# A change to a kernel

A Trainium2 kernel in raw Bass. Each change is traced through the code before it is run; then its result is given, and at the end why.

## The inputs

From the reference program:

~~~python
D_MODEL = 1024
BATCH = 1
SEQ = 256
DEPTH = 2
A_HEADS = 4
A_KEY_DIM = 128
A_VAL_DIM = 128
A_KEY_WIDTH = A_HEADS * A_KEY_DIM
A_WIDTH = A_HEADS * A_VAL_DIM
HGRN_CHUNK = 64
B_WIDTH = D_MODEL - A_WIDTH
B_BLOCKS = 8
B_BLOCK_DIM = B_WIDTH // B_BLOCKS
B_CONV = 4
RG_C = 8.0
C_HEADS = 16
C_HEAD_DIM = D_MODEL // C_HEADS
Q_BLOCK = 128
D_FF = 2816
FFN_CONV = 3
EPS = 1e-6
N_EVEN = (DEPTH + 1) // 2
N_ODD = DEPTH // 2
EVEN_SIZES = (A_KEY_WIDTH, A_KEY_WIDTH, A_WIDTH, A_WIDTH, B_WIDTH, B_WIDTH)
EVEN_IN = sum(EVEN_SIZES)
ODD_SIZES = (D_MODEL, D_MODEL, D_MODEL, C_HEADS)
ODD_IN = sum(ODD_SIZES)
N_MIXERS = 2
N_EVEN_2 = (DEPTH + 1) // 2
N_ODD_2 = DEPTH // 2
MLA_HEADS = 16
QK_NOPE = 64
QK_ROPE = 32
V_DIM = 64
Q_LORA = 384
KV_LORA = 256
MLA_IN = Q_LORA + KV_LORA + QK_ROPE
ROPE_THETA = 10000.0
NEG_INF = -1e30
S5_GROUP = 16
S5_GROUPS = D_MODEL // S5_GROUP
S5_STATE = 64
DT_MIN = 0.001
DT_MAX = 0.1
N_EXPERTS = 8
TOP_K = 2
D_FF_EXPERT = 3584
def setup_inputs(seed=0):
    out = dict(first_inputs(seed))
    for name, value in second_inputs(seed + 1).items():
        if name != "x":
            out[name + "_2"] = value
    return out
def setup_inputs(seed=0):
    import zlib
    import numpy as np
    out = dict(_drawn_inputs(seed))
    spreads = {}
    factors = {'hgrn_lb_logits': 4.924,
     'rg_ba': 8.0,
     'rg_bx': 8.0,
     'ffn_conv_b': 3.364,
     'mix_norm_2': 2.893,
     'mla_q_norm_2': 8.0,
     'mla_kv_norm_2': 5.224,
     's5_lambda_re_2': 64.0,
     's5_lambda_im_2': 26.824,
     's5_log_dt_2': 39.2,
     's5_b_re_2': 59.384,
     's5_b_im_2': 50.248,
     's5_c_re_2': 29.936,
     's5_c_im_2': 51.24,
     'ffn_norm_2': 3.825}
    for name, (base, spread) in spreads.items():
        noise = np.random.default_rng([zlib.crc32(name.encode()), seed]).standard_normal(out[name].shape)
        drawn = base * np.exp(spread * noise) if base else spread * noise
        out[name] = __import__('jax').numpy.asarray(drawn.astype(out[name].dtype))
    for name, factor in factors.items():
        out[name] = (out[name] * factor).astype(out[name].dtype)
    return out
~~~

## The kernel

This version passes the check below. Parts that the changes do not touch are left out, as marked.

~~~python
from contextlib import ExitStack
import numpy as np
import concourse.bass as bass
from concourse import mybir
P = 128
T = 256
D = 1024
KD = D // P
HEADS = 16
HD = D // HEADS
ROPE = 32
EPS = 1e-6
# ... lines 13 to 31 left out
RING = 4
# ... lines 33 to 36 left out
CAP = 88
# ... lines 38 to 44 left out
TURN_B = float(np.float32(np.floor((2 * np.pi - TURN_A) * 2.0**21) / 2.0**21))
TURN_C = float(np.float32(2 * np.pi - TURN_A - TURN_B))
INV_TURN = float(np.float32(1 / (2 * np.pi)))
# ... lines 48 to 59 left out
        per = UNIT_TILES if k == KD else tiles
# ... lines 61 to 128 left out
    def wait(self, n=None):
        self.eng.wait_ge(self.sem, self.n if n is None else n)
def build_program(nc, a):
    ctx = ExitStack()
    with ctx:
# ... lines 134 to 156 left out
        tiny = sb("tiny", [P, 24, 8])
        idx = sb("idx", [P, 2, 8], mybir.dt.uint32)
        col = sb("col", [P, 32])
        crowded = sb("crowded", [P, 1], mybir.dt.int32)
        pos_i = sb("pos_i", [1, T], mybir.dt.int32)
        rows_in = nc.dram_tensor("rows_in", (EXPERTS * T, D), F32, kind="Internal").ap()
        rows_out = nc.dram_tensor("rows_out", ((EXPERTS + 2) * CAP, D), F32, kind="Internal").ap()
# ... lines 164 to 168 left out
        before = cst[:, CST["before"]:CST["before"] + P]
# ... lines 170 to 194 left out
        def y_sum(d):
            return ps[:, d // 5, d % 5 * CAP:d % 5 * CAP + CAP]
        def pair(f, k):
            return ps[:, 4 + f % 2 * 2 + k, 0:T]
        def gate_up(f, k):
            return ps[:, 4 + f % 2, k * CAP:(k + 1) * CAP]
# ... lines 201 to 206 left out
        slot_free = sem("slot_free")
# ... lines 208 to 229 left out
        act_own, dve_own = sem("act_own"), sem("dve_own")
# ... lines 231 to 249 left out
        moe_free = sem("moe_free")
# ... lines 251 to 310 left out
        xg = part(12, 3)[:, 0:KD * CAP].rearrange("p (a n) -> p a n", a=KD)
        first_picks = [part(i)[:, 0:2 * CAP].rearrange("p (g n) -> p g n", g=2) for i in (22, 23)]
        ye = part(18, 4)[0:CAP]
        weighted = part(17)[:, 0:2 * CAP].rearrange("p (g n) -> p g n", g=2)
        place = part(23)[0:CAP]
        ysum = part(26, 3)[:, 0:KD * CAP].rearrange("p (a n) -> p a n", a=KD)
# ... lines 317 to 332 left out
        (LMAX, LD0, LD1, LD2, LSUM, LREC, LB, OML, SPA, SPE, SPL, SPM, SP4, SP8, LG0, LG1, MX0, MX1,
         IX0, IX1, CB0, CB1, GA, GB) = range(24)
        scale_of = {"fox": 1.0, "mla": float(np.float32((HD + ROPE) ** -0.5))}
# ... lines 336 to 349 left out
        xl = lead[0][0:CAP, 2 * D:3 * D]
# ... lines 351 to 353 left out
        no_rows = mixT[0:CAP, 0:4].rearrange("p a n -> p (a n)")
        block = ctx.enter_context(nc.Block())
        @block.sync
        def _(sp):
# ... lines 358 to 374 left out
                    with sp.Fori(0, fours) as i:
                        for u in range(SLOTS):
                            load(u, i * SLOTS + u)
                for u in range(fours * SLOTS, len(sizes)):
                    if name == "even_in" and u == 0:
                        continue
                    load(u, u)
                    if name == "ffn2" and u == SLOTS - 1:
                        sp.wait_ge(x_ready, 6 * KD)
                        sp.dma_start(cT, a["s5_cT"]).then_inc(s5_loaded, 16)
                        sp.dma_start(bexp, a["s5_b"]).then_inc(s5_loaded, 16)
                    if name == "even_in" and u == 1:
                        for dst, small in ((rgw[:, :, :, :], "rgw"), (wf[:, :, :], "wf"),
                                           (wr[:, :, :], "wr"), (pos_i[:, :], "positions")):
                            sp.dma_start(dst, a[small]).then_inc(late_loaded, 16)
            def left(s):
                return SLOTS + max(n for n in range(len(LOADED)) if n % SLOTS == s) + 1
            def load_up(h, unit):
                sp.dma_start(ups[h], a["w_moe"][bass.ds(unit, 1), :, 0:UP].rearrange(
                                 "o p n -> p (o n)")).then_inc(moe_up_loaded[h], 16)
            def load_down(h, unit):
                sp.dma_start(downs[h], a["w_moe"][bass.ds(unit, 1), :, UP:UP + DOWN].rearrange(
                                 "o p n -> p (o n)")).then_inc(moe_down_loaded[h], 16)
            for h in range(RING):
                for s in lead_slots[0:1 if h < 3 else 2]:
                    sp.wait_ge(slot_free, left(s))
                sp.dma_start(lead_ups[h], a["w_moe"][h, :, 0:UP]
                             ).then_inc(slot_loaded[lead_slots[h // 3]], 16)
            for h in range(RING):
                sp.dma_start(lead_downs[h], a["w_moe"][h, :, UP:UP + DOWN]
                             ).then_inc(slot_loaded[lead_slots[1]], 16)
            for h in range(RING):
                for s in ring_slots[0:1 if h < 3 else 2]:
                    sp.wait_ge(slot_free, left(s))
                load_up(h, RING + h)
            for h in range(RING):
                load_down(h, RING + h)
            last = EXPERTS * FE_TILES // RING - 1
            sp.wait_ge(up_ready, 2 * (FT0["moe"] + RING) + 2)
            load_up(0, 2 * RING)
            with sp.Fori(2, last) as i:
                for h in range(RING):
                    sp.wait_ge(up_ready, i * (2 * RING) + (2 * (FT0["moe"] + h - RING) + 4))
                    load_up((h + 1) % RING, i * RING + (h + 1))
                    sp.wait_ge(moe_free, i * RING + h + 1)
                    load_down(h, i * RING + h)
            for h in range(RING):
                if h + 1 < RING:
                    sp.wait_ge(up_ready, 2 * (FT0["moe"] + (last - 1) * RING + h) + 4)
                    load_up(h + 1, last * RING + h + 1)
                sp.wait_ge(moe_free, last * RING + h + 1)
                load_down(h, last * RING + h)
            for g in range(2):
                sp.wait_ge(out_taken, 2 * (g + 1))
                sp.dma_start(a["out"][g], proj[:, 0:8].rearrange("p a n -> p (a n)")[
                    :, g * D:(g + 1) * D]).then_inc(out_stored, 16)
            sp.wait_ge(out_stored, 32)
        @block.gpsimd
        def _(pool):
            pool.memset(ones[:, :], 1.0).then_inc(cleared, 1)
            pool.memset(xbp[:, :, 0:3], 0.0).then_inc(cleared, 1)
            pool.memset(no_rows, 0.0).then_inc(cleared, 1)
            pool.wait_ge(late_loaded, 16 * 4)
            pool.wait_ge(cleared, 3)
            for e in range(EXPERTS):
                pool.dma_start(rows_in[e * T:e * T + CAP, :], no_rows).then_inc(mo["scattered"], 16)
            for e in range(EXPERTS - 1, EXPERTS + 2):
                pool.dma_start(rows_out[e * CAP:(e + 1) * CAP, :], no_rows
                               ).then_inc(mo["scattered"], 16)
            pool.wait_ge(hg["scopied"], 2)
            pool.affine_select(out=sc, in_=sc, pattern=[[0, 16], [1, CHUNK]], base=0,
                               channel_multiplier=-1, compare_op=ALU.is_ge, fill=0.0
                               ).then_inc(hg["masked"], 1)
            pool.wait_ge(mix_ready, KD)
            for b in (0, 2):
                pool.tensor_copy(mask3[:, b * P:(b + 1) * P], mask).then_inc(at["maskmade"], 1)
            pool.memset(mask3[:, P:2 * P], 0.0).then_inc(at["maskmade"], 1)
            def load(e):
                if e > 2:
                    pool.wait_ge(mo["loaded"], 16 * (e - 2))
                pool.dma_start(xl, rows_in[e * T:e * T + CAP, :]).then_inc(mo["loaded"], 16)
            pool.wait_ge(mo["scattered"], ZEROED)
            pool.wait_ge(mo["rows"], 3)
            for n in range(4):
                pool.indirect_dma_start(
                    out=rows_in, out_offset=bass.IndirectOffsetOnAxis(ap=slot_row[:, n:n + 1], axis=0),
                    in_=hrow[:, n // 2], in_offset=None).then_inc(mo["scattered"], 16)
            pool.wait_ge(mo["scattered"], ZEROED + 16 * 4)
            pool.wait_ge(moe_free, RING + RING)
            load(2)
            for e in range(EXPERTS - 1):
                if e + 3 < EXPERTS:
                    pool.wait_ge(mo["gathered"], 2 * (e + 3))
                    load(e + 3)
                pool.wait_ge(mo["yeready"], 2 * e + 2)
                pool.dma_start(rows_out[e * CAP:(e + 1) * CAP, :], ye).then_inc(mo["ystored"], 16)
            pool.wait_ge(mo["ystored"], 16 * (EXPERTS - 1))
            for n in range(4):
                pool.indirect_dma_start(
                    out=returned[:, n], out_offset=None, in_=rows_out,
                    in_offset=bass.IndirectOffsetOnAxis(ap=back_row[:, n:n + 1], axis=0)
                    ).then_inc(mo["returned"], 16)
            pool.wait_ge(mo["returned"], 16 * 4)
        @block.scalar
        def _(act):
            own = Order(act, act_own)
            def squares(name, src, ready, first, at_=0):
                for c in range(dict(NORMS)[name]):
                    act.wait_ge(ready, first + c + 1)
                    act.activation(sq[:, at_ + c], src[:, c], ACT.Square).then_inc(sq_ready, 1)
            def root(name):
                n = NORM_NO[name]
                act.wait_ge(sum_ready, n + 1)
                if n:
                    act.wait_ge(rstd_ready, n)
                act.activation(rms[:, :], sum_of(name), ACT.Sqrt, bias=EPS,
                               scale=1.0 / (P * dict(NORMS)[name])).then_inc(rms_ready, 1)
            def pre_norm(name):
                squares(name, xT, x_ready, (X_VERSION[name] - 1) * KD)
                root(name)
            def late_norm(name, gain, i0, table=None):
                for c in range(KD):
                    act.wait_ge(x_ready, (X_VERSION[name] - 1) * KD + c + 1)
                    act.activation(hT[:, c], xT[:, c], ACT.Copy, scale=v(gain, i0 + c)
                                   ).then_inc(h_ready, 1)
                    act.activation(sq[:, c], xT[:, c], ACT.Square).then_inc(sq_ready, 1)
                root(name)
                if table:
                    act.activation(stat[:, 0, 0:1], ones[:, 0:1], table)
            def take(phase, i, dst, func=ACT.Copy, **kw):
                n = TILE0[phase] + i
                act.wait_ge(tile_ready, n + 1)
                src = (ps[:, 2 + n % 2, 0:T] if phase == "s5_in" else
                       glu_tile(i) if phase == "s5_glu" else
                       even_tile(i) if phase == "even_in" else work(n))
                act.activation(dst, src, func, **kw).then_inc(tile_taken, 1)
            def post_linear_norm(phase, name):
                for i in range(KD + 1):
                    if i < KD:
                        take(phase, i, yT[:, i])
                    if i:
                        act.wait_ge(tile_taken, TILE0[phase] + i)
                        act.activation(sq[:, i - 1], yT[:, i - 1], ACT.Square).then_inc(sq_ready, 1)
                root(name)
            def post_ffn_norm(no, name):
                for i in range(KD):
                    act.wait_ge(acc_ready, no * KD + i // 2 * 2 + 2)
                    act.activation(sq[:, i], acc(i), ACT.Square).then_inc(sq_ready, 1)
                root(name)
            def hgrn_rglru():
                def gates(j):
                    for k, (dst, bias) in enumerate(((gr_, "rg_ba"), (gi_, "rg_bx"))):
                        act.wait_ge(rg["product"], j // 2 * 4 + 4)
                        act.activation(dst[:, j], gate(j, k), ACT.Sigmoid, bias=v(bias, j)
                                       ).then_inc(rg["gates"], 1)
                def outputs(b):
                    act.wait_ge(hg["out"], b + 1)
                    act.activation(oo[:, b * 512:(b + 1) * 512], ps[:, 2 + b, :], ACT.Copy
                                   ).then_inc(hg["outtaken"], 1)
                    act.activation(sq[:, 2 * b:2 * b + 2].rearrange("p a n -> p (a n)"),
                                   ps[:, 2 + b, :], ACT.Square).then_inc(hg["outtaken"], 1)
                for i in range(4):
                    take("even_in", i, proj[:, 4 + i], ACT.Sigmoid)
                take("even_in", 4, proj[:, 8])
                act.wait_ge(hg["forget"], 4)
                act.activation(lf, proj[:, 4:8].rearrange("p a n -> p (a n)"), ACT.Ln
                               ).then_inc(hg["logf"], 1)
                take("even_in", 5, proj[:, 9])
                take("even_in", 6, proj[:, 10])
                act.wait_ge(hg["bcum"], 4)
                act.activation(eb, bc, ACT.Exp).then_inc(hg["exps"], 1)
                act.activation(en, bc, ACT.Exp, scale=-1.0).then_inc(hg["exps"], 1)
# ... lines 547 to 709 left out
            def s5_parameters(k):
# ... lines 711 to 718 left out
                act.activation(s5p[:, COS], s5p[:, ABS], ACT.Sin, scale=-1.0,
                               bias=float(np.pi / 2)).then_inc(s5["trig"], 1)
            def mla():
# ... lines 722 to 729 left out
                act.activation(cos, mag_, ACT.Sin, scale=-1.0, bias=float(np.pi / 2)
# ... lines 731 to 746 left out
            def s5_mixer():
# ... lines 748 to 755 left out
                def sincos(q):
# ... lines 757 to 761 left out
                    act.activation(scs[q % 2], scs[q % 2], ACT.Sin, scale=-TWO_PI_SAFE,
                                   bias=float(np.pi / 2)).then_inc(s5["sincos"], 1)
# ... lines 764 to 816 left out
            def experts_gathered():
                with act.Fori(0, EXPERTS * FE_TILES // 4) as i:
                    for j in range(4):
                        n = i * 4 + (FT0["moe"] + j)
                        act.wait_ge(up_ready, 2 * n + 2)
                        act.activation(gbuf[j][:, 0:CAP], gate_up(j, 0), ACT.Silu
                                       ).then_inc(gate_act, 1)
            def experts():
                act.wait_ge(mo["flag"], 1)
                with act.If(act.value_load(crowded[0:1, 0:1], min_val=0, max_val=1) == 1):
# ... lines 827 to 837 left out
                with act.Else():
                    experts_gathered()
                    act.activation(stat[:, 0, 0:1], ones[:, 0:1], ACT.Sqrt)
                    act.wait_ge(moe_free, RING + EXPERTS * FE_TILES)
                    act.activation(ysum[:, 5:8], ps[:, 1, 0:3 * CAP].rearrange("p (a n) -> p a n", a=3),
# ... lines 843 to 845 left out
                    act.activation(ye[:, 512:1024], ps[0:CAP, 3, :], ACT.Copy
# ... lines 847 to 911 left out
        def _(pe):
# ... lines 913 to 946 left out
            def linear(phase, src, ready, first, some=None, ring=WORK, bank0=4):
                tiles, k = LINEAR[phase]
                per = UNIT_TILES if k == KD else tiles
                for i in some or range(tiles):
# ... lines 951 to 962 left out
                    if i % per == per - 1 or i == tiles - 1:
                        pe.wait_ge(tile_ready, n + 1)
                        pe.sem_inc(slot_free, 1)
# ... lines 966 to 976 left out
            def feed_forward(phase):
# ... lines 978 to 1026 left out
                pe.sem_inc(slot_free, 1)
            def dense_seven(phase):
# ... lines 1029 to 1097 left out
                pe.sem_inc(slot_free, 1)
            def hgrn_rglru():
                tiles = LINEAR["even_in"][0]
                def project(i):
# ... lines 1102 to 1115 left out
                    if i % UNIT_TILES == UNIT_TILES - 1 or i == tiles - 1:
                        pe.wait_ge(tile_ready, i + 1)
                        pe.sem_inc(slot_free, 1)
# ... lines 1119 to 1265 left out
            def values(phase, src, k, n0):
                units = len(phase_units(phase))
                for half in range(2):
# ... lines 1269 to 1277 left out
                    if units == 2 or half == 1:
                        pe.wait_ge(at["vtile"], n0 + 2 * half + 2)
                        pe.sem_inc(slot_free, 1)
# ... lines 1281 to 1341 left out
            def s5_mixer():
# ... lines 1343 to 1376 left out
                def glu(i, chunks):
# ... lines 1378 to 1389 left out
                    if chunks[-1] == KD - 1:
                        m.then_inc(tile_ready, 1)
                        if i % UNIT_TILES == UNIT_TILES - 1 or i == 2 * KD - 1:
                            pe.wait_ge(tile_ready, n + 1)
                            pe.sem_inc(slot_free, 1)
# ... lines 1395 to 1486 left out
            def experts_dense():
                pe.sem_inc(mo["gathered"], 2 * EXPERTS)
# ... lines 1489 to 1509 left out
                def expert(e, first):
# ... lines 1511 to 1518 left out
                    def down(f):
# ... lines 1520 to 1524 left out
                        m.then_inc(moe_free, 1)
# ... lines 1526 to 1533 left out
                pe.wait_ge(moe_free, RING + EXPERTS * FE_TILES)
                pe.sem_inc(acc_ready, KD)
# ... lines 1536 to 1541 left out
            def experts_gathered():
                def gather(e):
                    pe.wait_ge(mo["pick"], 2 * e + 2)
                    for b in range(2):
                        for k in range(4):
                            c = 4 * b + k
                            for g in range(2):
                                for s in range(0, P, STRIP):
                                    m = pe.matmul(ps[s:s + STRIP, 2 * e + b, k * CAP:(k + 1) * CAP],
# ... lines 1551 to 1554 left out
                def turn_rows(loads):
                    pe.wait_ge(mo["loaded"], loads)
                    for b in range(2):
                        for k in range(4):
                            for s in range(0, P, STRIP):
                                o = (4 * b + k) * P + s
                                m = pe.matmul(ps[s:s + STRIP, 2 + b, k * CAP:(k + 1) * CAP],
                                              xl[:, o:o + STRIP], ident[0:CAP, 0:CAP],
                                              start=True, stop=True, skip_group_check=True)
                        m.then_inc(mo["gathered"], 1)
                def turn_sums(copies, bank0=6):
                    pe.wait_ge(mo["yetaken"], copies)
                    for d in range(KD):
                        m = pe.transpose(ps[0:CAP, bank0 + d // 4, d % 4 * P:d % 4 * P + P],
# ... lines 1569 to 1571 left out
                def turn_place():
                    pe.wait_ge(mo["weighted"], 2)
                    for g in range(2):
                        m = pe.transpose(ps[0:CAP, 2, g * P:(g + 1) * P], weighted[:, g], ident)
# ... lines 1576 to 1596 left out
                def down(j, loads, hids):
# ... lines 1598 to 1603 left out
                    for d in range(KD):
                        for s in range(0, P, STRIP):
                            o = d * P + s
                            m = pe.matmul(y_sum(d)[s:s + STRIP], w[:, o:o + STRIP],
                                          hid[j][:, 0:CAP], start=False, stop=False,
                                          skip_group_check=True)
                    m.then_inc(moe_free, 1)
# ... lines 1611 to 1657 left out
            def experts():
                pe.sem_inc(moe_free, RING)
# ... lines 1660 to 1663 left out
                with pe.If(pe.value_load(crowded[0:1, 0:1], min_val=0, max_val=1) == 0):
# ... lines 1665 to 1667 left out
            pe.sem_inc(slot_free, SLOTS)
# ... lines 1669 to 1704 left out
        def _(dve):
            own = Order(dve, dve_own)
# ... lines 1707 to 2173 left out
                    dve.wait_ge(s5["bu"], q + 1)
                    own.mark(dve.tensor_tensor(E, ur, sin_, ALU.mult))
                    own.mark(dve.tensor_tensor(B, ui, sin_, ALU.mult))
                    dve.wait_ge(s5["sincos"], 2 * q + 2)
                    own.mark(dve.tensor_tensor(C, ui, cos_, ALU.mult))
                    dve.tensor_tensor(A, ur, cos_, ALU.mult).then_inc(s5["rotated"], 1)
                    if q + 1 < KD:
                        if q:
                            dve.wait_ge(s5["state"], q)
                        turns(q + 1)
                    own.wait()
                    if q + 1 < KD:
                        phase(q + 1)
                    own.mark(dve.tensor_tensor(flat(C), flat(C), flat(E), ALU.subtract))
                    dve.wait_ge(s5["rotated"], q + 1)
                    own.mark(dve.tensor_tensor(flat(A), flat(A), flat(B), ALU.add))
                    own.wait()
                    for src, dst in ((A, B), (C, E)):
                        for j in range(4):
                            own.mark(dve.tensor_tensor_scan(
                                dst[:, j],
                                s5p[:, MAG2, 4 * q + j:4 * q + j + 1].to_broadcast([P, PAIRS]),
                                src[:, j], 0.0, ALU.mult, ALU.add))
                    if q:
                        skip(q - 1)
                    own.wait()
                    dve.tensor_tensor(flat(A), flat(B), flat(cos_), ALU.mult)
                    own.mark(dve.scalar_tensor_tensor(out=flat(C), in0=flat(E), scalar=-1.0,
                                                      in1=flat(sin_), op0=ALU.mult, op1=ALU.mult))
                    own.wait()
                    dve.scalar_tensor_tensor(out=flat(B), in0=flat(B), scalar=-1.0,
                                             in1=flat(sin_), op0=ALU.mult, op1=ALU.mult)
                    dve.scalar_tensor_tensor(out=flat(E), in0=flat(E), scalar=-1.0,
                                             in1=flat(cos_), op0=ALU.mult, op1=ALU.mult
                                             ).then_inc(s5["state"], 1)
                skip(KD - 1)
                dve.tensor_tensor(wr[:, :, :], wr[:, :, :], v("ffn_norm", 8, KD).rearrange(
                    "p (c o) -> p c o", o=1).to_broadcast([P, KD, EXPERTS]), ALU.mult
                    ).then_inc(rt["weights"], 1)
                dve.wait_ge(rt["weights"], 1)
                for c in range(KD):
                    dve.wait_ge(tile_taken, TILE0["s5_glu"] + 2 * c + 2)
                    step(dve.tensor_tensor(mixT[:, c], mixT[:, c], sq[:, c], ALU.mult))
                    dve.tensor_tensor(xT[:, c], xT[:, c], mixT[:, c], ALU.add).then_inc(x_ready, 1)
            def skip(q):
                dve.wait_ge(s5["y"], q + 1)
                dve.scalar_tensor_tensor(out=sq[:, q], in0=proj[:, q], scalar=v("s5_d", q),
                                         in1=ps[:, q % 2, 0:T], op0=ALU.mult, op1=ALU.add
                                         ).then_inc(s5["ysum"], 1)
            def router():
                dve.wait_ge(rt["logits"], 1)
                ix = tiny[:, IX0:IX0 + 2, :]
                lg = [col[:, 8 + 8 * g:16 + 8 * g] for g in range(2)]
                dve.tensor_copy(col[:, 8:24], ps[:, 2, 0:16]).then_inc(rt["sums"], 1)
                dve.wait_ge(rt["sums"], 1)
                for g in range(2):
                    own.mark(dve.max(tiny[:, MX0 + g, :], lg[g]))
                own.wait()
                for g in range(2):
                    own.mark(dve.max_index(idx[:, g, :], tiny[:, MX0 + g, :], lg[g]))
                own.wait()
                step(dve.tensor_copy(ix, idx[:, :, :]))
                for g in range(2):
                    own.mark(dve.tensor_scalar(tiny[:, LD0 + g, :], iota8, tiny[:, IX0 + g, 1:2], None,
                                               ALU.is_equal))
                own.wait()
                for g in range(2):
                    dve.scalar_tensor_tensor(out=sel[:, g], in0=iota8, scalar=tiny[:, IX0 + g, 0:1],
                                             in1=tiny[:, LD0 + g, :], op0=ALU.is_equal, op1=ALU.add
                                             ).then_inc(mo["sel"], 1)
                dve.wait_ge(rt["root"], 2)
                step(dve.reciprocal(col[:, 2:4], col[:, 0:2]))
                for g in range(2):
                    dve.tensor_scalar(tiny[:, GA, g:g + 1], tiny[:, MX0 + g, 1:2],
                                      tiny[:, MX0 + g, 0:1], col[:, 2 + g:3 + g], ALU.subtract,
                                      ALU.mult).then_inc(rt["diff"], 1)
                dve.wait_ge(mo["sel"], 2)
                dve.wait_ge(mo["pos"], 1)
                own.mark(dve.tensor_reduce(tiny[:, LMAX, 0:1], ps[:, 3, 16:24], AX.X, ALU.max))
                own.mark(dve.scalar_tensor_tensor(
# ... lines 2254 to 2260 stand in the diff
                picks(0)
                picks(1)
                dve.wait_ge(rt["exp"], 1)
                step(dve.tensor_scalar(tiny[:, GB, 0:2], tiny[:, GA, 0:2], 1.0, None, ALU.add))
                step(dve.reciprocal(tiny[:, GB, 0:2], tiny[:, GB, 0:2]))
                step(dve.tensor_tensor(tiny[:, GA, 0:2], tiny[:, GA, 0:2], tiny[:, GB, 0:2],
                                       ALU.mult))
                for g in range(2):
                    own.mark(dve.tensor_scalar(tiny[:, LG0 + g, :], iota8, tiny[:, IX0 + g, 0:1],
                                               tiny[:, GB, g:g + 1], ALU.is_equal, ALU.mult))
                    own.mark(dve.tensor_scalar(tiny[:, LD0 + g, :], iota8, tiny[:, IX0 + g, 1:2],
                                               tiny[:, GA, g:g + 1], ALU.is_equal, ALU.mult))
                own.wait()
                for g in range(2):
                    dve.tensor_tensor(tiny[:, CB0 + g, :], tiny[:, LG0 + g, :], tiny[:, LD0 + g, :],
                                      ALU.add).then_inc(rt["comb"], 1)
                dve.wait_ge(rt["comb"], 2)
                slot_rows()
            def slot_rows():
                for g in range(2):
                    for k in range(2):
                        own.mark(dve.scalar_tensor_tensor(
                            out=where[:, 2 * g + k, :], in0=iota8, scalar=tiny[:, IX0 + g, k:k + 1],
                            in1=posm[:, g], op0=ALU.is_equal, op1=ALU.mult))
                own.wait()
                step(dve.tensor_reduce(where[:, 4, 0:4], where[:, 0:4, :], AX.X, ALU.add))
                for at_, rows in ((0, T), (4, CAP)):
                    own.mark(dve.scalar_tensor_tensor(
                        out=where[:, 5, at_:at_ + 4].rearrange("p (g k) -> p g k", g=2),
                        in0=tiny[:, IX0:IX0 + 2, 0:2], scalar=float(rows),
                        in1=where[:, 4, 0:4].rearrange("p (g k) -> p g k", g=2),
                        op0=ALU.mult, op1=ALU.add))
                own.wait()
                dve.tensor_copy(idx[:, 0, :], where[:, 5, :]).then_inc(mo["rows"], 1)
            def picks(e):
                count = cst[:, CST["time"] + T // 2:CST["time"] + T // 2 + CAP]
                for g in range(2):
                    dve.tensor_scalar(first_picks[e][:, g], count, posm[:, g, e:e + 1], col[:, 2 + g:3 + g],
                                      ALU.is_equal, ALU.mult).then_inc(mo["pick"], 1)
            def final_norm():
                for g in range(2):
                    dve.wait_ge(fin["root"], g + 1)
                    step(dve.reciprocal(col[:, 6 + g:7 + g], col[:, 4 + g:5 + g]))
                    for half in range(2):
                        dve.scalar_tensor_tensor(
                            out=tokens(2 * g + half), in0=tokens(2 * g + half),
                            scalar=col[:, 6 + g:7 + g], in1=gain_row[:, half * 512:(half + 1) * 512],
                            op0=ALU.mult, op1=ALU.mult).then_inc(out_taken, 1)
            def experts_gathered():
                count = cst[:, CST["time"] + T // 2:CST["time"] + T // 2 + CAP]
                def take_input(e):
                    for b in range(2):
                        dve.wait_ge(mo["gathered"], 2 * e + b + 1)
                        dve.tensor_tensor(
                            xg[:, 4 * b:4 * b + 4],
                            ps[:, (2 if e else 0) + b, 0:4 * CAP].rearrange("p (c n) -> p c n", c=4),
                            v("ffn_norm", 8 + 4 * b, 4).rearrange("p (c o) -> p c o", o=1
                                                                  ).to_broadcast([P, 4, CAP]),
                            ALU.mult).then_inc(mo["xready"], 1)
                def weights(e):
                    for g in range(2):
                        dve.tensor_scalar(weighted[:, g], count, posm[:, g, e:e + 1],
                                          tiny[:, CB0 + g, e:e + 1], ALU.is_equal, ALU.mult
                                          ).then_inc(mo["weighted"], 1)
                def hidden(e, f):
                    n = e * FE_TILES + FT0["moe"] + f
                    dve.wait_ge(gate_act, n + 1)
                    dve.tensor_tensor(hid[f % 4][:, 0:CAP], gbuf[f % 4][:, 0:CAP],
                                      gate_up(f, 1), ALU.mult).then_inc(hid_ready, 1)
                def take_sums(e):
                    dve.wait_ge(moe_free, RING + (e + 1) * FE_TILES)
                    for d, n in ((0, 5), (5, 3))[0:1 if e == EXPERTS - 1 else 2]:
                        dve.tensor_copy(ysum[:, d:d + n], ps[:, d // 5, 0:n * CAP].rearrange(
                            "p (a n) -> p a n", a=n)).then_inc(mo["yetaken"], 1)
                def take_turned(e):
                    if e:
                        dve.wait_ge(mo["ystored"], 16 * e)
                    for b in range(1 if e == EXPERTS - 1 else 2):
                        dve.wait_ge(mo["yturned"], 2 * e + b + 1)
                        dve.tensor_copy(ye[:, b * 512:(b + 1) * 512],
                                        ps[0:CAP, (2 if e == EXPERTS - 1 else 6) + b, :]
                                        ).then_inc(mo["yeready"], 1)
                def add(n, bank):
                    dve.wait_ge(mo["spread"], n + 1)
                    return dve.tensor_tensor(tokens(n), tokens(n), ps[:, bank, :], ALU.add)
                def add_returned(n):
                    g, k = divmod(n, 2)
                    step(dve.scalar_tensor_tensor(
                        out=tok[:, g], in0=returned[:, n], scalar=tiny[:, (GB, GA)[k], g:g + 1],
                        in1=tok[:, g] if k else vtok[:, g], op0=ALU.mult, op1=ALU.add))
                take_input(0)
                dve.wait_ge(mo["htaken"], 4)
                for e in range(EXPERTS):
                    for f in range(FE_TILES):
                        if f % RING == 0 and f < FE_TILES - RING:
                            if f == 0:
                                dve.wait_ge(mo["xready"], 2 * GROUPS * e + 2)
                            dve.sem_inc(mo["xready"], 2)
                        if f == FE_TILES - 1 and e < EXPERTS - 1:
                            dve.wait_ge(up_ready, 2 * (e * FE_TILES + FT0["moe"] + f) + 2)
                            take_input(e + 1)
                        hidden(e, f)
                        if e == 0 and f in (RING, RING + 1):
                            g = f - RING
                            dve.wait_ge(moe_free, RING + RING)
                            dve.tensor_scalar(hrow[:, g], vtok[:, g], col[:, 2 + g:3 + g], None,
                                              ALU.mult).then_inc(mo["rows"], 1)
                        if e and f == 0:
                            take_turned(e - 1)
                        if e == EXPERTS - 2 and f == WEIGHTED_AT:
                            weights(e + 1)
                        if e == EXPERTS - 1 and f == 1:
                            dve.wait_ge(mo["pturned"], 1)
                            dve.tensor_copy(place, ps[0:CAP, 2, 0:T]).then_inc(mo["place"], 1)
                        if e == EXPERTS - 1 and RETURN_AT <= f < RETURN_AT + 4:
                            if f == RETURN_AT:
                                dve.wait_ge(mo["returned"], 16 * 4)
                            add_returned(f - RETURN_AT)
                    take_sums(e)
                take_turned(EXPERTS - 1)
                for n in range(4):
                    add(n, 4 + n).then_inc(fin["tokens"], 1)
            def experts():
                with dve.If(dve.value_load(crowded[0:1, 0:1], min_val=0, max_val=1) == 1):
                    dve.sem_inc(mo["rows"], 2)
                    dve.sem_inc(mo["yeready"], 2 * EXPERTS)
                    for g in range(2):
                        dve.tensor_scalar(mixd[g], ident, col[:, 2 + g:3 + g], None, ALU.mult
                                          ).then_inc(rt["diag"], 1)
                    dve.wait_ge(rt["taken"], 4)
                    feed_forward("moe", False)
                    add_accumulated(3)
                    dve.wait_ge(out_turned, 2)
                    for n in range(4):
                        dve.tensor_copy(tokens(n), ps[:, 2 * (n % 2) + n // 2, :]
                                        ).then_inc(fin["tokens"], 1)
                with dve.Else():
                    experts_gathered()
            for g in range(2):
                dve.wait_ge(lead_act, g + 1)
                step(dve.reciprocal(col[:, 2 + g:3 + g], col[:, g:g + 1]))
                for some in ((slice(0, D),), (slice(0, D // 2), slice(D // 2, D)))[g]:
                    dve.tensor_scalar(vtok[:, g, some], xin[:, g, some], col[:, 2 + g:3 + g], None,
                                      ALU.mult).then_inc(lead_dve, 1)
            dve.wait_ge(small_loaded, 16 * 2)
            for c in range(KD):
                dve.wait_ge(x_turned, c // 2 * 2 + 2)
                dve.tensor_scalar(hT[:, c], acc(c), v("norm_gains", c), None, ALU.mult
                                  ).then_inc(h_ready, 1)
            own.mark(dve.tensor_tensor(tiny[:, LMAX, 0:4], v("lb_logits", 0, 4), v("lb_logits", 4, 4),
                                       ALU.max))
            own.wait()
            step(dve.tensor_tensor(tiny[:, LMAX, 0:4], tiny[:, LMAX, 0:4], v("lb_logits", 8, 4),
                                   ALU.max))
            for r in range(3):
                dve.tensor_tensor(tiny[:, LD0 + r, 0:4], v("lb_logits", 4 * r, 4),
                                  tiny[:, LMAX, 0:4], ALU.subtract).then_inc(lead_dve, 1)
            dve.wait_ge(lead_act, 3)
            step(dve.tensor_tensor(tiny[:, LSUM, 0:4], tiny[:, LD0, 0:4], tiny[:, LD1, 0:4], ALU.add))
            step(dve.tensor_tensor(tiny[:, LSUM, 0:4], tiny[:, LSUM, 0:4], tiny[:, LD2, 0:4],
                                   ALU.add))
            step(dve.reciprocal(tiny[:, LREC, 0:4], tiny[:, LSUM, 0:4]))
            step(dve.tensor_tensor(tiny[:, LB, 0:4], tiny[:, LD0, 0:4], tiny[:, LREC, 0:4], ALU.mult))
            step(dve.tensor_scalar(tiny[:, OML, 0:4], tiny[:, LB, 0:4], -1.0, 1.0, ALU.mult, ALU.add))
            step(dve.tensor_scalar(tiny[:, SPM, 0:4], v("rg_lambda", 0, 4), -1.0, 0.0, ALU.mult,
                                   ALU.max))
            dve.wait_ge(lead_act, 4)
            step(dve.tensor_tensor(tiny[:, SPM, 0:4], tiny[:, SPM, 0:4], tiny[:, SPL, 0:4], ALU.add))
            dve.tensor_scalar(tiny[:, SP4, 0:4], tiny[:, SPM, 0:4], RG_C / 2, None, ALU.mult
                              ).then_inc(rg["rate"], 1)
            dve.tensor_scalar(tiny[:, SP8, 0:4], tiny[:, SPM, 0:4], -RG_C, None, ALU.mult
                              ).then_inc(rg["rate"], 1)
            for c in range(KD):
                dve.wait_ge(x_turned, KD + c // 2 * 2 + 2)
                dve.tensor_copy(xT[:, c], acc(c)).then_inc(x_ready, 1)
            dve.wait_ge(cleared, 2)
            hgrn_rglru()
            dve.wait_ge(mix_ready, mix0["even_out"] + KD)
            weight_sums("ffn0", 0, 0)
            weight_sums("ffn0", 0, 1)
            post_norm("n1", 8)
            input_sums("ffn0")
            dense_seven("ffn0", True)
            post_norm("n3", 24, acc)
            fox()
            dve.wait_ge(mix_ready, mix0["odd_out"] + KD)
            weight_sums("ffn1", 0, 0)
            weight_sums("ffn1", 0, 1)
            post_norm("n5", 40)
            input_sums("ffn1")
            dense_seven("ffn1", True)
            post_norm("n7", 56, acc)
            mla()
            dense_seven("ffn2", False)
            add_accumulated(2)
            s5_mixer()
            router()
            dve.wait_ge(mo["flag"], 1)
            experts()
            final_norm()
def weight_tiles(w):
    k, n = w.shape
    return w.reshape(k // P, P, n // P, P).transpose(1, 2, 0, 3)
def linear_units(w, sizes):
    flat = weight_tiles(w).reshape(P, -1)
    out, at = np.zeros((len(sizes), P, max(sizes)), w.dtype), 0
    for i, n in enumerate(sizes):
        out[i, :, :n] = flat[:, at:at + n]
        at += n
# ... lines 2470 to 2574 left out
~~~

## The check

Each version is built for the chip and then run in the instruction-level simulator with its race detector on. The run must end, and the outputs must be finite and agree with the reference within bounds. A version can fail by a data race, a semaphore race, a deadlock, NaN or inf, wrong values, a read of memory that it has not written, or a refusal by the build. The simulator fills memory that was never written with NaN and refuses most reads of bytes that still belong to an earlier tile.

## Change 1, to the kernel above

~~~diff
--- before.py
+++ after.py
@@ -2254,7 +2254,7 @@
                     out=posm[:].rearrange("p g n -> p (g n)"), in0=ps[:, 3, 0:16], scalar=1.0,
                     in1=sel[:].rearrange("p g n -> p (g n)"), op0=ALU.add, op1=ALU.mult))
                 own.wait()
-                dve.tensor_scalar(crowded[:, :], tiny[:, LMAX, 0:1], float(CAP), None, ALU.is_gt
+                dve.tensor_scalar(crowded[:, :], tiny[:, LMAX, 0:1], 10.0, None, ALU.is_gt
                                   ).then_inc(mo["flag"], 1)
                 dve.tensor_scalar(posm[:], posm[:], -1.0, None, ALU.add).then_inc(mo["posm"], 2)
                 dve.wait_ge(mo["posm"], 2)
~~~

### Trace

1. The diff has one hunk. In `router()`, the `tensor_scalar` that writes `crowded` now compares `tiny[:, LMAX, 0:1]` with the immediate 10.0 instead of `float(CAP)` = 88.0. Shapes, output, engine and the `mo["flag"]` increment of 1 are unchanged.

2. Is the new operand legal? An fp32 immediate replaces another fp32 immediate on the Vector engine. The input is SBUF and the output is the same int32 [P, 1] tile. `own.wait()` still precedes the read of LMAX. This closes.

3. What does the flag become? LMAX is the maximum over `ps[:, 3, 16:24]`, eight per-expert numbers that were compared with the slot capacity CAP, so they are counts. T = 256 tokens each choose two of eight experts, giving 512 picks. Some expert has at least 512/8 = 64. Before, 64 or a little more could stay at or below 88; now 64 > 10 always holds. The flag is 1 for any input. The `value_load` range `min_val=0, max_val=1` still holds.

4. Do all engines take the same side? Scalar tests `== 1`, Vector tests `== 1`, and PE tests `== 0` for its If body. All read `crowded[0:1, 0:1]`. Vector and Scalar wait on `mo["flag"]`; the wait on PE lies in lines 1660 to 1663, left out, and is unchanged. They all take the dense side, and `experts_gathered` is skipped.

5. Sync and gpsimd do not branch. Does gpsimd stall? Zeroing gives `mo["scattered"]` its `ZEROED` value. `pool.wait_ge(mo["rows"], 3)`: `slot_rows` gives 1, and the dense side gives `dve.sem_inc(mo["rows"], 2)`, total 3. The gathered side also gives 1 + 2. `mo["gathered"]`: the last wait is at e = 4, `2 * (e + 3)` = 14; PE adds `2 * EXPERTS` = 16. `mo["yeready"]`: waits are 2, 4, ... up to 14 at e = 6; Vector adds 16. `moe_free` reaches 8 through the initial RING = 4 and four dense `down` increments. No wait is starved.

6. Does sync stall? Its last `moe_free` wait is `last * RING + h + 1`, at most EXPERTS*FE_TILES. The dense side has `m.then_inc(moe_free, 1)` per down, and waits for `RING + EXPERTS * FE_TILES`, the same final count as the gathered side. The `up_ready` increments of the dense side are left out.

7. Could the idle gather DMAs go out of bounds? A scatter index is `e * T + pos`, pos at most 255, so at most 7*256 + 255 = 2047, inside EXPERTS*T = 2048 rows. A return index is `e * CAP + pos`, at most 7*88 + 255 = 871, inside (8 + 2)*88 = 880 rows. Positions above CAP are within bounds.

8. Could they read unwritten DRAM? `rows_in` rows e*T to e*T+87 are zeroed for each e, and `load` reads exactly those. `rows_out` blocks 7, 8, 9 are zeroed, and blocks 0 to 6 are stored from `ye` before `returned` is gathered. Row 871 lies in block 9. This closes.

9. Could these DMAs collide with dense work in SBUF? They read `hrow` and `ye` (`part(18, 4)`) and write `xl` and `returned`. On the dense side nothing shown writes `hrow` or `ye` first, and the sem_incs release these DMAs early. `hrow` and `returned` are placed in omitted lines, as are the dense side's `mixd` and hidden buffers. The Trainium skill says the completion semaphore is the ordering for a DMA, so an overlap there would be a real race. Printed lines neither show such an overlap nor exclude it. Successive `xl` loads wait on `mo["loaded"]`: load(3) waits 16, load(4) waits 32.

10. Does the dense result reach the output? Vector scales `mixd[g]`, runs the feed-forward, `add_accumulated(3)`, waits `out_turned` 2, copies four `tokens(n)` and gives `fin["tokens"]` 4, as `add` does on the other side. `final_norm` is common. Combination weights come from CB0/CB1 for every expert, so no expert is dropped. The values should be the same sum computed densely.

11. Weighing: the change forces a complete fallback whose counts balance and whose idle DMAs have sized bounds. The riskiest access is gpsimd's `ye` and `returned` traffic beside dense buffers; the release counts are covered by the explicit sem_incs, while the places of `returned` and of the dense buffers stay unseen. No printed line leads to a failure, so the forecast is a pass, slower, with a race as the main alternative.

Verdict before the run: it passes the check (chance of passing: 71 in 100).

### Result

The version failed with a data race.

~~~text
RaceCondition: Single-core race (core 0)
READ(slot1) without proper synchronization with prior op WRITE(slot1) that updates slot_loaded1 to 240, but this READ only waited on slot_loaded1 >= 224. Both are SDMA packets (numbered per (queue, engine) ring, over the whole run, in the order their producers registered them): prior is packets on HWDGE queue of SP (qSPDynamicHW) engines 0,1,2,3,4,5,6,7,8,9,10,11,12,13,14,15 (#68 on engine 0); current is packets on SWDGE queue 0 (qPoolDynamic) engines 0,1,2,3,4,5,6,7,8,9,10,11,12,13,14,15 (#11 on engine 0): different DMA queues, and nothing but a waited semaphore orders packets across queues.  [cut]
Prior Instruction I-241 :  SP DMACopy wait:S[slot_free]>=58 out=[dt.float32@slot1_set:[[6144, 128], [1, 2048]]] in=[dt.float32@in_w_moe_set:[[3072, 128], [1, 2048]]] queue=qSPDynamicHW mode=Copy oob_is_err=True cce_op=AluOpType.bypass single_packet=False ant_dge_precooked=True  update:S[slot_loaded1]+=16
Current Instruction I-392 :  PL DMACopy out=[dt.float32@rows_in_set:[[1024, 2048], [1, 1024]]] in=[dt.float32@slot1_set:[[6144, 128], [1, 1024]], dt.uint32@idx_set:[[16, 128], [1, 1]], R[Pool_last_index_390]] queue=qPoolDynamic mode=Copy oob_is_err=True cce_op=AluOpType.bypass single_packet=False ant_dge_precooked=False  update:S[mo_scattered]+=16
~~~

## Trying a fix

The message, cut after its ring description, names SP's copy into slot1: 2048 elements per partition, waiting for slot_free >= 58 and raising slot_loaded1 to 240. That shape fits a `lead_ups` load. Pool's scatter reads 1024 elements of slot1 with only 224 covered, so `hrow` likely lies there. In `experts_gathered`, Vector waits for `moe_free` at RING + RING before writing `hrow` and raising `mo["rows"]`. The changed 10.0 selects the dense side, where `dve.sem_inc(mo["rows"], 2)` completes 1 + 2 = 3 at once. Step 9 saw the early release but not this writer. The scatter needs that load landed first, which it likely has once the four leading tiles are consumed. Pool already waits for that before `load(2)`; moving the wait above the scatters also covers the later `ye` and `returned` traffic, and Vector does not block before its feed-forward.

~~~diff
--- before.py
+++ after.py
@@ -456,4 +456,5 @@
             pool.wait_ge(mo["scattered"], ZEROED)
             pool.wait_ge(mo["rows"], 3)
+            pool.wait_ge(moe_free, RING + RING)
             for n in range(4):
                 pool.indirect_dma_start(
@@ -461,5 +462,4 @@
                     in_=hrow[:, n // 2], in_offset=None).then_inc(mo["scattered"], 16)
             pool.wait_ge(mo["scattered"], ZEROED + 16 * 4)
-            pool.wait_ge(moe_free, RING + RING)
             load(2)
             for e in range(EXPERTS - 1):
~~~

PE raises `moe_free` to 8 only after four `down` calls, which likely follow its waits for the leading weights, so the scatter then reads landed bytes. No count changes, and the gathered side already implied this wait through `mo["rows"]`. Vector is free to feed PE, so no cycle appears. The remaining risk is a hidden overlap of `ye` or `returned` with dense buffers, or a fault in the dense path itself; a pass is likelier than not. Chance of passing: 70 in 100.

The patched version deadlocked.

~~~text
DeadlockException: Deadlock detected!
simulate(): machine quiescent with 10 timeline(s) still parked — deadlock:
  Core 0: DVE waits for an instruction of its own.
  The program has branches, so an instruction said to be still to come may never run.
  Core 0: DVE is stuck at I-14358 (TensorScalarPtr, kernel.py:2305): dve_own (Sem136) is 832 and must be >= 836. DVE I-14361 (Reciprocal, kernel.py:2303) would add 1, but comes 2 instructions after this wait, on the same engine.
  Core 0: PL is stuck at I-14379 (EventSemaphore, just after kernel.py:473): barrier_Pool_Activation_PE_DVE_SP_gather (Sem96) is 2 and must be >= 4. SP I-14376 (Drain, just after kernel.py:429) would add 1, but comes 3 instructions after I-360, where SP is stuck; 1 more instruction would add to it.
[cut]
~~~

### A second try, on top of the first

The first try's cause held: its race is gone, and a fault behind it now shows. In `final_norm`, Vector waits for `dve_own` at 836 and sees 832, after group 0's `reciprocal` has added its one; I-14361 is group 1's. `Order` apparently counts marks while the code is built, so `own` includes both sides of the branch. The only marks printed in Vector's `experts_gathered` are the four `step` calls of `add_returned`, and the 10.0 skips them: 836 - 832 = 4. The gathered side passes with the same totals, so the dense side likely adds no marks. It must supply four. Since `own` has been waited on before the branch, `dve.sem_inc(dve_own, 4)` at the end of the dense branch balances it without touching `final_norm`. Pool is at the final barrier; of the four arrivals it needs, two have come. The message is cut after that.

~~~diff
--- before.py
+++ after.py
@@ -2395,4 +2395,5 @@
                         dve.tensor_copy(tokens(n), ps[:, 2 * (n % 2) + n // 2, :]
                                         ).then_inc(fin["tokens"], 1)
+                    dve.sem_inc(dve_own, 4)
                 with dve.Else():
                     experts_gathered()
~~~

With four added, `dve_own` is 835 before the first `reciprocal` and 836 after it, so the wait counts exactly that instruction and the second group's likewise. SP is stuck just before the end and likely waits only for `out_taken`, which `final_norm` then supplies. The new increment follows every earlier marked wait. What remains is a race in the last steps or wrong values from the dense sums, which no run has yet compared. Chance of passing: 85 in 100.

The patched version passed the check.

The runs confirm that the moved wait ends the reported race and that the missing marks were four; the patched version was not run on a chip. It cures both faults and keeps the dense side, whose first four `down` calls now come before the scatters. The first try says the move "also covers the later `ye` and `returned` traffic"; that already stood behind the wait before `load(2)`. Its "Vector does not block before its feed-forward" is false: `dve.wait_ge(rt["taken"], 4)` stands before `feed_forward("moe", False)`. What raises `rt["taken"]` is left out, but the passing run shows no cycle through it. That `hrow` lies in slot1 follows from the message, whose Pool copy into `rows_in` is the scatter from `hrow`. That the dense side adds no marks, and that its `down` calls follow the waits for the lead weights, was inferred without the left-out lines.

## Why change 1 failed

The deciding rule for the race is in the message: only a waited semaphore orders packets across queues. The Trainium skill's DMA page agrees. Before the change, Vector's wait on `moe_free` in `experts_gathered` carried that order to the scatters through `mo["rows"]`; the dense side's `sem_inc` carries the count without the wait.

What is scattered on the dense side is still not `hrow` data, but in the printed lines nothing uses it: `xl` is read only by `turn_rows` in `experts_gathered`, and the dense output does not use `returned`. As far as those lines show, the reported race would therefore not corrupt a chip's output.

The second fault has its own rule: a semaphore target kept in Python while both sides of a branch are emitted holds only if whichever side runs adds all the increments that were counted for both. Equal marks on the two sides would not be enough, since Python would count them twice. Without the four, the wait in `final_norm` would hang on a chip too. In the original kernel the flag stayed 0 in the check, so the gathered side supplied them.

The trace in hindsight. Step 9 came close. It named the early release and `hrow`, but claimed that "on the dense side nothing shown writes `hrow`" and let the unseen placement decide. The printed `Else` side makes `hrow` wait for `moe_free` 8 before it is written, a strong hint that its bytes belong to lead weights until then. Gpsimd's own `moe_free` wait stood only after the scatters.

Step 11 called the release counts "covered by the explicit sem_incs". They cover progress, not ordering.

Step 5 holds for gpsimd's waits, which are its subject. No step visited `dve_own`: step 10 passed `final_norm` as common without its wait, and step 11's "counts balance" is false. Four `add_returned` calls go through `step` on the gathered side, with no printed compensation on the dense side. That pointed to the hang after the branch which the first try's run then showed.

To carry over. When a changed predicate selects another branch, check for each `sem_inc` that stands in for skipped work which waits that work also carried, and which unbranched DMAs it now releases early. Also check, for any semaphore count kept in Python, that whichever side runs adds all that was counted for both sides before a wait that includes it.
